# A change to a kernel

A Trainium2 kernel in Tile. Each change is traced through the code before it is run; then its result is given, and at the end why.

## The inputs

From the reference program:

~~~python
D_MODEL = 1024
BATCH = 1
SEQ = 1024
DEPTH = 1
DEC_BATCH = 1
DEC_SEQ = 256
PAST_LEN = 128
HEAD_DIM = 64
RWKV_HEADS = 8
RWKV_W = RWKV_HEADS * HEAD_DIM
ATT_Q_HEADS = 8
ATT_KV_HEADS = 2
ATT_GROUP = ATT_Q_HEADS // ATT_KV_HEADS
ATT_W = ATT_Q_HEADS * HEAD_DIM
ATT_KV_W = ATT_KV_HEADS * HEAD_DIM
N_DIRS = 2
D_DECAY_LORA = 64
D_AAA_LORA = 64
D_GATE_LORA = 128
D_FF = 2816
GRID_W = 64
ROPE_THETA = 10000.0
ROPE_AXIS_DIM = HEAD_DIM // 2
Q_BLOCK = 128
NORM_EPS = 1e-6
LNX_EPS = 64e-5
L2_EPS = 1e-12
RWKV_SIZES = [RWKV_W, RWKV_W, RWKV_W, N_DIRS * D_DECAY_LORA, N_DIRS * D_AAA_LORA, D_GATE_LORA]
RWKV_COLS = sum(RWKV_SIZES)
ATT_SIZES = [ATT_W, ATT_KV_W, ATT_KV_W]
ATT_COLS = sum(ATT_SIZES)
GATE_COLS = 2 * D_MODEL
N_IN_COLS = RWKV_COLS + ATT_COLS + GATE_COLS
kernel_name = "hybrid_rwkv7_axial_gqa_encoder"
_drawn_inputs = setup_inputs
def setup_inputs(seed: int = 0) -> dict:
    key = jax.random.key(seed)
    ks = jax.random.split(key, 24)
    f32 = jnp.float32
    L = DEPTH
    nrm = lambda k, shape, s: jax.random.normal(k, shape, f32) * s
    return {
        "x_prompt": jax.random.normal(ks[0], (BATCH, SEQ, D_MODEL), f32),
        "x_sample": jax.random.normal(ks[1], (DEC_BATCH, DEC_SEQ, D_MODEL), f32),
        "norm_g": 1.0 + nrm(ks[2], (L, 6, D_MODEL), 0.05),
        "ffn_w_gate": nrm(ks[3], (L, 2, D_MODEL, D_FF), D_MODEL ** -0.5),
        "ffn_w_up": nrm(ks[4], (L, 2, D_MODEL, D_FF), D_MODEL ** -0.5),
        "ffn_w_down": nrm(ks[5], (L, 2, D_FF, D_MODEL), D_FF ** -0.5),
        "w_in": nrm(ks[6], (L, D_MODEL, N_IN_COLS), D_MODEL ** -0.5),
        "mu_shift": jax.random.uniform(ks[7], (L, RWKV_COLS), f32, 0.1, 0.9),
        "w0": nrm(ks[8], (L, N_DIRS, RWKV_W), 0.5),
        "w_lora_up": nrm(ks[9], (L, N_DIRS, D_DECAY_LORA, RWKV_W), 0.1 * D_DECAY_LORA ** -0.5),
        "a0": nrm(ks[10], (L, N_DIRS, RWKV_W), 0.5),
        "a_lora_up": nrm(ks[11], (L, N_DIRS, D_AAA_LORA, RWKV_W), 0.1 * D_AAA_LORA ** -0.5),
        "g_lora_up": nrm(ks[12], (L, D_GATE_LORA, RWKV_W), D_GATE_LORA ** -0.5),
        "k_k": 0.85 + nrm(ks[13], (L, RWKV_W), 0.05),
        "k_a": 1.0 + nrm(ks[14], (L, RWKV_W), 0.05),
        "r_k": nrm(ks[15], (L, RWKV_HEADS, HEAD_DIM), 0.1),
        "lnx_w": 1.0 + nrm(ks[16], (L, RWKV_W), 0.05),
        "lnx_b": nrm(ks[17], (L, RWKV_W), 0.01),
        "qk_norm_g": 1.0 + nrm(ks[18], (L, 2, HEAD_DIM), 0.05),
        "w_branch_a": nrm(ks[19], (L, RWKV_W, D_MODEL), RWKV_W ** -0.5),
        "w_branch_b": nrm(ks[20], (L, ATT_W, D_MODEL), ATT_W ** -0.5),
        "b_gate": nrm(ks[21], (L, 2, D_MODEL), 0.01),
        "w_out": nrm(ks[22], (L, D_MODEL, D_MODEL), D_MODEL ** -0.5),
    }
def setup_inputs(seed=0):
    import zlib
    import numpy as np
    out = dict(_drawn_inputs(seed))
    spreads = {}
    factors = {'w_lora_up': 6.85,
     'k_k': 163.792,
     'lnx_b': 29.989,
     'qk_norm_g': 6.263,
     'b_gate': 8.0,
     'a_lora_up': 5.31,
     'lnx_w': 3.365}
    for name, (base, spread) in spreads.items():
        noise = np.random.default_rng([zlib.crc32(name.encode()), seed]).standard_normal(out[name].shape)
        drawn = base * np.exp(spread * noise) if base else spread * noise
        out[name] = __import__('jax').numpy.asarray(drawn.astype(out[name].dtype))
    for name, factor in factors.items():
        out[name] = (out[name] * factor).astype(out[name].dtype)
    return out
~~~

## The kernel

This version passes the check below. Parts that the changes do not touch are left out, as marked.

~~~python
import contextlib
import itertools
import numpy as np
import concourse.bass as bass
from concourse import mybir
F32 = mybir.dt.float32
F32R = mybir.dt.float32r
F16 = mybir.dt.float16
BF16 = mybir.dt.bfloat16
I32 = mybir.dt.int32
AF = mybir.ActivationFunctionType
ALU = mybir.AluOpType
AX = mybir.AxisListType
PSUM = bass.MemoryType.PSUM
DRAM = bass.MemoryType.DRAM
D = 1024
NT = 1280
KD = 8
TT = 10
DFF = 2816
NF = 22
CH = [(0, 512), (512, 512), (1024, 256)]
ORD = [t for c, n in CH for t in range(c // 128, (c + n) // 128)]
FCH = [(c, 256) for c in range(0, NT, 256)]
# ... lines 25 to 33 stand in the diff
    def __init__(self, tc, I, O):
        self.tc, self.nc, self.I, self.O = tc, tc.nc, I, O
        self.ready = None
    def consts(self, pool):
        nc = self.nc
        self.junk = pool.tile([128, D], BF16, name="junk")
        self.epsc = pool.tile([128, 1], F32, name="epsc")
        nc.vector.memset(self.epsc, EPS)
        self.eps4 = pool.tile([128, 1], F32, name="eps4")
        nc.vector.memset(self.eps4, 4 * EPS)
        nc.scalar.activation(out=self.junk[:, 0:1], in_=self.epsc, func=AF.Sqrt)
    def loads(self, pool):
        nc, I = self.nc, self.I
        self.ident = pool.tile([128, 128], F32, name="ident")
        nc.sync.dma_start(out=self.ident, in_=I["c_ident"])
        self.par = pool.tile([128, I["par"].shape[1]], F32, name="par")
        nc.sync.dma_start(out=self.par, in_=I["par"])
    def halves(self, pool):
        self.parh = pool.tile([128, self.I["par"].shape[1]], F32, name="parh")
        self.nc.vector.tensor_scalar(out=self.parh, in0=self.par, scalar1=0.5, scalar2=None, op0=ALU.mult)
    def xin(self, t):
        return self.I["x_prompt"][t * 128:(t + 1) * 128] if t < 8 else self.I["x_sample"][(t - 8) * 128:(t - 7) * 128]
    def yout(self, t):
        return self.O["y_prompt"][t * 128:(t + 1) * 128] if t < 8 else self.O["y_sample"][(t - 8) * 128:(t - 7) * 128]
    def rstd(self, st, src, half=False, dve=None):
        nc = self.nc
        ss = st.tile([128, 1], F32, name="ss")
        if isinstance(src, list):
            s2 = st.tile([128, 2], F32, name="s2")
            for i, x in enumerate(src):
                nc.scalar.activation(out=self.junk[:, :D // 2], in_=x, func=AF.Square, accum_out=s2[:, i:i + 1])
            nc.vector.tensor_tensor(out=ss, in0=s2[:, 0:1], in1=s2[:, 1:2], op=ALU.add)
        elif dve is not None:
            nc.vector.scalar_tensor_tensor(out=dve, in0=src, scalar=1.0, in1=src, op0=ALU.mult, op1=ALU.mult, accum_out=ss)
        else:
            nc.scalar.activation(out=self.junk, in_=src, func=AF.Square, accum_out=ss)
        sd = st.tile([128, 1], F32, name="sd")
        if half:
            nc.scalar.activation(out=sd, in_=ss, func=AF.Sqrt, scale=4.0 / D, bias=self.eps4)
        else:
            nc.scalar.activation(out=sd, in_=ss, func=AF.Sqrt, scale=1.0 / D, bias=self.epsc)
        r = st.tile([128, 1], F32, name="r")
        nc.vector.reciprocal(r, sd)
        return r
    def htile(self, ci):
        n = CH[ci][1]
        return self.hp.tile([128, 2, KD, n], F32R, name="hT", tag=f"h{n}")
    def split(self, dst_h, dst_l, src, half=False):
        if half:
            self.nc.scalar.mul(dst_h, src, 0.5)
            self.nc.vector.scalar_tensor_tensor(out=dst_l, in0=src, scalar=0.5, in1=dst_h.bitcast(F32), op0=ALU.mult, op1=ALU.subtract)
        else:
            self.nc.scalar.copy(dst_h, src)
            self.nc.vector.tensor_tensor(out=dst_l, in0=src, in1=dst_h.bitcast(F32), op=ALU.subtract)
    def wtile(self, src, width=D, half=False):
        if self.ready:
            got, self.ready = self.ready, None
            return got
        raw = self.wp.tile([128, width], F32, name="wraw")
        self.nc.sync.dma_start(out=raw, in_=src)
        h = self.wp.tile([128, width], F32R, name="whi")
        l = self.wp.tile([128, width], F32R, name="wlo")
        self.split(h, l, raw, half)
        return h, l
    def projT(self, ps, wh, wl, hT, tag, emit):
        nc = self.nc
        for ci, (c0, n) in enumerate(CH):
            p = ps.tile([128, 512], F32, name="pp", tag=tag)
            h = hT[ci]
            i = 0
            for k in range(KD):
                ks = slice(k * 128, k * 128 + 128)
                for a, b in ((wh, 0), (wh, 1), (wl, 0)):
                    nc.tensor.matmul(p[:, :n], lhsT=a[:, ks], rhs=h[:, b, k], start=i == 0, stop=i == 23)
                    i += 1
            emit(ci, p)
    def slot(self, c, k):
        if c in ("B11", "B21"):
            return self.hA[:, 4 * (c == "B21") + k]
        i = 5 * k + ("B22", "T3", "T1", "T2", "T4").index(c)
        if i < 8:
            return self.hB[:, i]
        if 12 <= i < 16:
            return self.hE[:, i - 12]
# ... lines 118 to 128 stand in the diff
        for j, (x, dg) in enumerate(xs):
            o, i = p[:, j * 128:(j + 1) * 128], x[:, k * 128:(k + 1) * 128]
            if dg is None:
                self.nc.tensor.transpose(o, i, self.ident)
            else:
                self.nc.tensor.matmul(o, lhsT=i, rhs=dg, start=True, stop=True)
    def hilo(self, h, l, p, gk):
        nc = self.nc
        nc.scalar.activation(out=h, in_=p, func=AF.Copy, scale=gk)
        nc.vector.scalar_tensor_tensor(out=l, in0=p, scalar=gk, in1=h.bitcast(F32), op0=ALU.mult, op1=ALU.subtract)
    def first_chunk(self, ps, xs, gcol):
        for k in range(KD):
            p = ps.tile([128, 512], F32, name="ptr", tag="mm")
# ... lines 142 to 184 stand in the diff
        pool, tag = self.ring[i]
        o = pool.tile([128, 2, 512], F32R, name="op", tag=tag)
        self.split(o[:, 0, :n], o[:, 1, :n], src)
        return o
    def blocks(self, W, w, which):
        out = {}
        for n in which:
            out[n] = W.tile([128, 512], F32, name="w2", tag="w2")
            c = 512 * (int(n[2]) - 1)
            self.nc.sync.dma_start(out=out[n], in_=w[int(n[1]) - 1][:, c:c + 512])
        return out
    def prod(self, out, o, rhs, start, stop):
        i = 0
        for k in range(4):
            ks = slice(k * 128, k * 128 + 128)
            for a, b in ((0, 0), (0, 1), (1, 0)):
                self.nc.tensor.matmul(out, lhsT=o[:, a, ks], rhs=rhs(k, b), start=start and i == 0, stop=stop and i == 11, skip_group_check=True)
# ... lines 202 to 209 stand in the diff
            if j == 0:
                nc.scalar.activation(out=sg[i][:, s], in_=p, func=AF.Silu)
            else:
                nc.vector.tensor_tensor(out=sg[i][:, s], in0=sg[i][:, s], in1=p, op=ALU.mult)
        mm = lambda name: ps.tile([128, 512], F32, name=name, tag="mm")
        X, T = bank or (mm("X"), mm("T"))
        A = self.blocks(W, w, ("A11", "A12", "A21", "A22"))
        x1 = W.tile([128, 512], F32, name="x1", tag="x1")
        o = self.opr(A["A11"])
        self.prod(X, o, comb("B11"), True, True)
        nc.scalar.copy(x1, X)
        self.prod(T[:, :256], o, tail(0), True, False)
        o = self.opr(A["A12"])
        self.prod(T[:, :256], o, tail(1), False, True)
        direct(0, slice(1024, NT), T[:, :256])
        self.prod(X, o, comb("B21"), False, True)
        direct(0, slice(0, 512), X)
        o = self.opr(A["A21"])
        self.prod(T[:, 256:], o, tail(0), True, False)
        if early:
            o = self.opr(A["A22"])
            self.prod(T[:, 256:], o, tail(1), False, True)
# ... lines 232 to 242 stand in the diff
        nc.vector.tensor_tensor(out=u, in0=x1, in1=Y, op=ALU.add)
        self.prod(Z, self.opr(S["S1"]), comb("T1"), True, True)
        p5 = sc("p5")
        nc.scalar.copy(p5, Z)
        self.prod(V, self.opr(S["S3"]), comb("T3"), True, True)
        v = sc("v")
        nc.vector.tensor_tensor(out=v, in0=u, in1=V, op=ALU.add)
        self.prod(Z, self.opr(S["S4"]), comb("B22"), False, True)
        c12 = sg[0][:, 512:1024] if j == 0 else x1
        nc.vector.tensor_tensor(out=c12, in0=u, in1=Z, op=ALU.add)
        if j == 0:
            nc.scalar.activation(out=c12, in_=c12, func=AF.Silu)
        else:
            nc.vector.tensor_tensor(out=sg[0][:, 512:1024], in0=sg[0][:, 512:1024], in1=c12, op=ALU.mult)
        o = self.opr(A["A22"])
        if not early:
            self.prod(T[:, 256:], o, tail(1), False, True)
            direct(1, slice(1024, NT), T[:, 256:])
        self.prod(V, o, comb("T4"), False, True)
        c21, c22 = (sg[1][:, 0:512], sg[1][:, 512:1024]) if j == 0 else (u, v)
        nc.vector.tensor_tensor(out=c22, in0=v, in1=p5, op=ALU.add)
        nc.vector.tensor_tensor(out=c21, in0=u, in1=V, op=ALU.add)
        if j == 0:
            nc.scalar.activation(out=sg[1][:, 0:1024], in_=sg[1][:, 0:1024], func=AF.Silu)
# ... lines 267 to 274 stand in the diff
                for p in parts:
                    next(p)
# ... lines 277 to 317 stand in the diff
            wh, wl = self.wtile(wgate[i])
            o = W.tile([128, NT], F32, name="go", tag="t5")
            def eg(ci, p):
                c0, n = CH[ci]
                nc.scalar.activation(out=o[:, c0:c0 + n], in_=p[:, :n], func=AF.Tanh, scale=0.5, bias=self.parh[:, bg + i:bg + i + 1])
            self.projT(ps, wh, wl, hT, "gu", eg)
            nc.sync.dma_start(out=gate_d[i], in_=o)
            yield
        return (piece(i) for i in range(16))
    @staticmethod
    def pipeline(pieces):
        last = None
        for p in pieces:
            next(p)
            if last is not None:
                for _ in last:
                    pass
            last = p
            yield 1
        for _ in last:
            pass
    def head_rstd(self, W, ps, tag, sq, ones, first, keep=None):
        nc = self.nc
        p = ps.tile([128, TT, 2], F32, name="phs", tag=tag)
        for t in range(TT):
            nc.tensor.matmul(p[:, t], lhsT=sq[:, t * 128:t * 128 + 128], rhs=ones[:, 0:65:64], start=True, stop=True)
# ... lines 344 to 354 left out
        for _ in range(4):
# ... lines 356 to 371 left out
    def bcast_row(self, pool, src, name, n=D):
# ... lines 373 to 385 left out
def rwkv_consts():
    i = np.arange(64)
    lo = (i[:, None] > i[None]).astype(np.float32)
# ... lines 389 to 391 left out
    gb = np.concatenate([lo, lo + eye], 1)
# ... lines 393 to 409 left out
class Bufs:
    def __init__(self, pool, n, more=None):
        self.pool, self.n, self.more = pool, n, more
    def tile(self, shape, dt, name, tag=None):
        tag = tag or name
        if self.more and tag in self.more.n:
            return self.more.tile(shape, dt, name, tag)
        return self.pool.tile(shape, dt, name=name, tag=tag, bufs=self.n.get(tag, 1))
# ... lines 418 to 438 left out
class Rwkv:
    NB, PK, LAG, NAR, AHEAD, NI = 7, 1, 2, 8, 1, 4
    HP, BP = (0, 2), (1, 3)
    def __init__(self, kk, cp):
        self.k, self.nc = kk, kk.nc
        nc, I = self.nc, kk.I
# ... lines 445 to 475 left out
    def prep_weights(self, q, W):
        nc, I = self.nc, self.k.I
        qs = slice(q * 128, q * 128 + 128)
        raw = W.tile([128, 2, 2, 128], F32, name="lraw", tag="sao")
# ... lines 480 to 482 left out
        hi = W.tile([128, 2, 2, 128], F32R, name="lhi")
        nc.scalar.copy(hi, raw)
        lo = W.tile([128, 2, 2, 128], F32R, name="llo")
# ... lines 486 to 492 left out
    def loop_consts(self, ep, cp):
        nc, I, kk = self.nc, self.k.I, self.k
# ... lines 495 to 511 left out
        for i in range(self.NAR):
            ar = (ep if i < 2 else cp).tile([128, 4, 2, 2, 64], F32, name=f"AR{i}")
# ... lines 514 to 521 left out
    def pad_copy(self, pad, ci, p):
        c0, n = CH[ci]
# ... lines 524 to 533 left out
    def half(self, name, i):
        c = PCOL[name] + i
        return self.k.parh[:, c:c + 1]
# ... lines 537 to 554 left out
        out = WO.tile([128, NT], F32, name="xs", tag=tag)
# ... lines 556 to 591 left out
    def prep(self, q, got, ci, W, ps):
        nc = self.nc
        c0, n = FCH[ci]
        cs, cc = slice(c0, c0 + n), slice(c0 // 64, (c0 + n) // 64)
        m = n // 64
        hi, lo, gup = got["w"]
# ... lines 598 to 617 left out
        for d in range(2):
# ... lines 619 to 635 left out
            AR = W.tile([128, m, 2, 64], F32, name="ar", tag="ak")
# ... lines 637 to 639 left out
            BK = W.tile([128, m, 2, 64], F32, name="bk", tag="ak")
# ... lines 641 to 666 left out
        for _ in self.k.head_rstd(W, ps, tag, sq, self.bo, lambda v, p: nc.vector.tensor_scalar(
                out=v, in0=p, scalar1=1e-24, scalar2=None, op0=ALU.max)):
            pass
        for c0, n in CH:
# ... lines 671 to 674 left out
    def fetch(self, pp, segs, W, out):
        nc, q = self.nc, pp["q"]
        for d, (sg, early) in enumerate(segs):
            cc = slice(4 * sg, 4 * sg + 4)
            AR = self.AR[self.ar_no % len(self.AR)]
# ... lines 680 to 686 left out
    def front(self, pp, sd, cf, cb, W, ps, TG, res):
# ... lines 688 to 694 left out
        for d in range(2):
            AR, BK = sd[d]
# ... lines 697 to 699 left out
        tr = ps.tile([128, 2, 128], F32, name="tr", tag=TG["x"])
# ... lines 701 to 717 left out
        TT_ = W.tile([128, 2, 128], F32, name="TT", tag="TT")
        res.update(gs=gs, BKt=BKt, UV=UV, TT=TT_, Bm=Bm, Bl=Bl)
# ... lines 720 to 750 left out
        nc.vector.scalar_tensor_tensor(out=ind["TT"], in0=tt[:, :, 1], scalar=2.0, in1=m, op0=ALU.mult, op1=ALU.add)
        yield
    def chain(self, pp, sd, st, cf, cb, ind, W, ps, TG, first, early):
# ... lines 754 to 756 left out
        S = st["S"]
# ... lines 758 to 783 left out
        for d in range(2):
            for h in range(2):
                hs = slice(64 * h, 64 * h + 64)
                nc.tensor.matmul(sp[hs, d], lhsT=BKt[:, d, hs], rhs=UV[:, d, hs], start=True, stop=True)
        yp = ps.tile([128, 2, 64], F32, name="yp", tag=TG["s"])
        for d in range(2):
            for x in range(1 if first else 2):
                for h in range(2):
                    hs = slice(64 * h, 64 * h + 64)
# ... lines 793 to 815 left out
        for c0, n in FCH:
# ... lines 817 to 827 left out
        for c0, n in FCH:
# ... lines 829 to 847 left out
    def run(self, W, ps, TG, emit):
        nc = self.nc
        steps, pairs = [], []
        for q in range(4):
            pp = dict(q=q)
            st = {"p": {"S": None}, "s": {"S": None}}
            for nm, base, n, j in (("p", 0, 16, 0), ("p", 0, 16, 1), ("s", 16, 4, 0), ("p", 0, 16, 2), ("p", 0, 16, 3)):
# ... lines 855 to 858 left out
                for i in range(4):
                    s = 4 * j + i
                    steps.append(dict(pair=pair, pp=pp, st=st[nm], cf=base + s, cb=base + n - 1 - s, first=s == 0, early=s < n // 2,
                                      last=False, n=len(steps)))
# ... lines 863 to 865 left out
        packs, done = [], set()
# ... lines 867 to 869 left out
        while chain_n < NS or bg:
            tick += 1
            for i in range(self.NI):
# ... lines 873 to 880 left out
                if slots[i] is None and packs and packs[0][1] + self.LAG <= tick and (tick + i) % 2 == 0:
                    n, _ = packs.pop(0)
# ... lines 883 to 918 left out
def att_consts():
    out = []
    for T in (1024, 256):
# ... lines 922 to 925 left out
        cs, sn = np.cos(ang), np.sin(ang)
# ... lines 927 to 929 left out
class Att:
# ... lines 931 to 940 left out
    def columns(self, W, ps, bo, hT, watt, qT, kT, Vt):
        nc, k = self.nc, self.k
        def piece(i):
            wh, wl = k.wtile(watt[i])
            x = W.tile([128, NT], F32, name="qk", tag="t5")
            def ev(ci, p):
                c0, n = CH[ci]
# ... lines 948 to 959 left out
            hi = W.tile([128, NT], F32R, name="qsq", tag="t5")
            sq = hi.bitcast(F32)
# ... lines 962 to 989 left out
    def run(self, W, st, ps, qT, kT, Vt, emit):
        nc, k = self.nc, self.k
        for b0, T in ((0, 1024), (1024, 256)):
            nk = T // 128
            for kv in range(2):
                kt = W.tile([128, 2, 1024], F32R, name="kt", tag="kt")
                nc.sync.dma_start(out=kt.bitcast(F32)[:, :, :T], in_=kT[:, 2 * kv:2 * kv + 2, b0:b0 + T])
                for hh in range(4):
# ... lines 998 to 1000 left out
                    for qb in range(T // 256):
# ... lines 1002 to 1004 left out
                            s = ps.tile([128, 1024], F32, name="sc", tag="sc")
# ... lines 1006 to 1029 left out
                        last = []
                        for kb in range(0, nk, 2):
# ... lines 1032 to 1037 left out
                            nc.scalar.copy(ph, p)
                            nc.vector.tensor_tensor(out=pl, in0=p, in1=ph.bitcast(F32), op=ALU.subtract)
                            last.append((kb, (ph, pl)))
                            if len(last) > VD:
                                values(*last.pop(0))
                        for x in last:
                            values(*x)
                        bt = W.tile([64, 256], F32, name="bt", tag="bt")
                        nc.scalar.copy(bt, o[64:128])
                        y = W.tile([64, 256], F32, name="yo", tag="yo")
                        nc.vector.tensor_tensor(out=y, in0=bt, in1=o[0:64], op=ALU.add)
                        emit(h, b0 + qb * 256, y)
                        yield
def build(tc, I, O):
    nc = tc.nc
    k = K(tc, I, O)
    with tc.tile_pool(name="cst", bufs=1) as cp, tc.tile_pool(name="dr", bufs=1, space=DRAM) as dr, \
            tc.tile_pool(name="st", bufs=4) as st:
        k.consts(cp)
        x1_d = dr.tile([NT, D], F32, name="x1_d")
        x2_d = dr.tile([NT, D], F32, name="x2_d")
        gate_d = dr.tile([16, 128, NT], F32, name="gate_d")
        qT = dr.tile([128, 8, NT], F32, name="qT_d")
        kT = dr.tile([128, 4, NT], F32, name="kT_d")
        mb_d = dr.tile([8, 128, NT], F32, name="mb_d")
# ... lines 1063 to 1075 stand in the diff
                    xt = {}
                    for t in PRE:
                        xt[t] = (k.xp if t < 8 else W).tile([128, D], F32, name="xt", tag="x" if t < 8 else "t5")
# ... lines 1079 to 1118 stand in the diff
                    W = Bufs(W0, {"t5": 3, "act": 2, "pad": 3})
                    ps = Bufs(ps, {"gu": 2})
                    rw.stage_consts(W0)
                    def emit_b(h, t0, y):
                        nc.sync.dma_start(out=yb_d[h // 2, 64 * (h % 2):64 * (h % 2) + 64, t0:t0 + 256], in_=y)
                    with tc.tile_pool(name="WA", bufs=1) as WA, tc.tile_pool(name="psA", bufs=1, space=PSUM) as psA:
                        ps.more = Bufs(psA, {"dn": 6})
                        at.consts(WA)
                        for _ in k.pipeline(at.columns(Bufs(WA, {"t5": 6}), ps, rw.bo, hT, I["watt"], qT, kT, Vt)):
                            pass
                    with tc.tile_pool(name="WB", bufs=1) as WB, tc.tile_pool(name="psB", bufs=1, space=PSUM) as psB:
                        ps.more = Bufs(psB, PSB)
                        WB = Bufs(WB, WBB)
                        att = at.run(WB, st, ps, qT, kT, Vt, emit_b)
                        gates = k.gates(W, ps, hT, I["wgate"], gate_d)
                        dense = itertools.chain(rw.low(W, ps, hT, I["wrw"]), itertools.islice(gates, 16 - NG))
                        for _ in k.pipeline(dense):
                            for _ in range(AB):
                                with tc.high_priority(offset=AP):
                                    next(att, 0)
                        for _ in att:
                            pass
                    with tc.tile_pool(name="WP", bufs=1) as WP, tc.tile_pool(name="psP", bufs=1, space=PSUM) as psP:
                        ps.more = Bufs(psP, PSP)
                        rw.prep_consts(WP, vp)
                        rw.columns(W, Bufs(WP, WPB), ps, hT, I["wrw"], gates)
        def branch(br, src, wblk, W, ps, emit, WY):
            w, ys = k.wtile(wblk[0], 512, True), []
            for c0, n in FCH:
                y = WY.tile([128, 2, 4, n], F32R, name="yT", tag="yT")
                raw = WY.tile([128, 4, n], F32, name="yr", tag="yr")
# ... lines 1150 to 1169 left out
        right, early = contextlib.ExitStack(), contextlib.ExitStack()
        k.wp = right.enter_context(tc.tile_pool(name="wp", bufs=2, side="right"))
        WD = Bufs(early.enter_context(tc.tile_pool(name="WD", bufs=1, side="right")), {"yT": 5, "g": NGD, "yr": 1})
        psD = early.enter_context(tc.tile_pool(name="psD", bufs=1, space=PSUM))
        with tc.tile_pool(name="E", bufs=1) as E, tc.tile_pool(name="W", bufs=1) as W0, tc.tile_pool(name="ps", bufs=1, space=PSUM) as ps:
            rw.loop_consts(E, W0)
            rw.run(Bufs(W0, RWB), Bufs(ps, RPB), {"g": "g", "i": "i", "z": "z", "s": "s", "x": "s", "f": "s"}, emit_a)
        late, xp = contextlib.ExitStack(), contextlib.ExitStack()
        with tc.tile_pool(name="hp", bufs=1) as hp:
            k.hp = Bufs(hp, {"h512": 2, "h256": 1})
            mT = [k.htile(ci) for ci in range(3)]
            with right:
# ... lines 1182 to 1185 left out
                with tc.tile_pool(name="WF", bufs=1) as WF, tc.tile_pool(name="psF", bufs=3, space=PSUM) as ps:
                    WF = Bufs(WF, WFB)
# ... lines 1188 to 1191 left out
                    for _ in branch(1, yb_d, I["wbb"], WD, lambda dt, ci: psD if dt < BD or ci == 0 else ps, emit_mb, WD):
                        pass
                early.close()
                with tc.tile_pool(name="W", bufs=1) as W0, tc.tile_pool(name="ps", bufs=4, space=PSUM) as ps:
                    W = Bufs(W0, {"g": NGA, "m": 3})
                    def emit_m(dt, ci, c0, n, g):
                        mb = W.tile([128, n], F32, name="mb", tag="m")
                        nc.sync.dma_start(out=mb, in_=mb_d[dt][:, c0:c0 + n])
                        nc.vector.tensor_tensor(out=g, in0=g, in1=mb, op=ALU.add)
                        ms = slice(c0 % 512, c0 % 512 + n)
                        k.split(mT[c0 // 512][:, 0, dt, ms], mT[c0 // 512][:, 1, dt, ms], g)
                    br_a = branch(0, ya_d, I["wba"], W, lambda dt, ci: ps, emit_m, YA)
                    next(br_a)
                    wo = []
                    def out_w(pool, hf):
                        w_ = pool.tile([128, 2, KD, 512], F32R, name=f"wo{hf}")
                        wo.append(w_)
                        for kk in range(KD):
                            raw = k.wp.tile([128, 512], F32, name="wraw")
                            nc.sync.dma_start(out=raw, in_=I["w_out"][kk * 128:kk * 128 + 128, 512 * hf:512 * hf + 512])
                            k.split(w_[:, 0, kk], w_[:, 1, kk], raw)
                            yield
                    first = out_w(right.enter_context(tc.tile_pool(name="wo", bufs=1, side="right")), 0)
                    for _ in br_a:
                        next(first, 0)
# ... lines 1217 to 1223 stand in the diff
                    for _ in out_w(W0, 1):
                        pass
                    gb = k.bcast_row(W0, I["ng"][3], "gb")
                    xt = {}
                    def out_tile(t):
                        ts = slice(t * 128, t * 128 + 128)
                        y = W.tile([128, D], F32, name="wo", tag="y4")
                        ci = next(i for i, (c, n) in enumerate(CH) if c <= t * 128 < c + n)
                        m, mo = mT[ci], t * 128 - CH[ci][0]
                        pp = []
                        for hf in range(2):
                            p = ps.tile([128, 512], F32, name="po", tag="mm")
                            pp.append(p)
                            i = 0
                            for kk in range(KD):
                                for a, b in ((0, 0), (0, 1), (1, 0)):
                                    nc.tensor.matmul(p, lhsT=m[:, a, kk, mo:mo + 128], rhs=wo[hf][:, b, kk], start=i == 0, stop=i == 23)
                                    i += 1
                            hs = slice(hf * 512, hf * 512 + 512)
                            nc.vector.tensor_tensor(out=y[:, hs], in0=p, in1=gb[:, hs], op=ALU.mult)
                        r = k.rstd(st, pp)
                        x = k.xp.tile([128, D], F32, name="xt", tag="x")
                        nc.sync.dma_start(out=x, in_=x1_d[ts])
                        nc.vector.scalar_tensor_tensor(out=y, in0=y, scalar=r, in1=x, op0=ALU.mult, op1=ALU.add)
                        nc.sync.dma_start(out=x2_d[ts], in_=y)
                        nc.scalar.activation(out=x, in_=y, func=AF.Copy, scale=k.rstd(st, y))
                        xt[t] = (x, None)
                    for i, t in enumerate(PRE):
                        out_tile(t)
                        if i == 5:
                            k.hA = k.hp.tile([128, 8, 2, 512], F32R, name="hA", tag="h512")
                            k.first_chunk(ps, [xt[t] for t in range(4)], 16)
                        if i == 7:
                            hT = k.htile(2)
                            k.plain_chunk(ps, [xt[t] for t in (8, 9)], 16, hT, 256)
            with tc.tile_pool(name="wp", bufs=2, side="right") as k.wp, tc.tile_pool(name="W", bufs=1, side="right") as W0:
                k.ring = [(k.wp, t) for t in ("wraw", "whi", "wlo")] * 2
                k.nop = 0
                W = Bufs(W0, FB)
                with xp, tc.tile_pool(name="EX", bufs=1) as EX:
                    k.hE = EX.tile([128, 4, 2, 512], F32R, name="hE")
# ... lines 1265 to 1279 stand in the diff
    v = {n: np.asarray(a) for n, a in v.items()}
    def cols(a):
        return np.asarray(a).reshape(-1, 128).T
    def blocks(w):
        m, n = w.shape[0] // 128, w.shape[1] // 128
        return w.reshape(m, 128, n, 128).transpose(2, 1, 0, 3).reshape(n, 128, m * 128)
    ng = v["norm_g"][0]
    gm, lv, bo = rwkv_consts()
    rope = att_consts()
    w_in = v["w_in"][0]
    o = {
        "x_prompt": v["x_prompt"][0], "x_sample": v["x_sample"][0],
# ... lines 1292 to 1294 left out
        "wgu": np.stack([np.stack([blocks(v["ffn_w_gate"][0, i]), blocks(v["ffn_w_up"][0, i])], 1) for i in range(2)]),
        "wd": v["ffn_w_down"][0],
        "wrw": blocks(w_in[:, :1920]), "watt": blocks(w_in[:, 1920:2688]), "wgate": blocks(w_in[:, 2688:]),
# ... lines 1298 to 1303 left out
def kernel(**inputs):
# ... lines 1305 to 1309 left out
    I = {n: nc.dram_tensor(n, a.shape, mybir.dt.from_np(a.dtype), kind="ExternalInput").ap() for n, a in arrays.items()}
# ... lines 1311 to 1315 left out
~~~

## The check

Each version is built for the chip and then run in the instruction-level simulator with its race detector on. The run must end, and the outputs must be finite and agree with the reference within bounds. A version can fail by a data race, a semaphore race, a deadlock, NaN or inf, wrong values, a read of memory that it has not written, or a refusal by the build. The simulator fills memory that was never written with NaN and refuses most reads of bytes that still belong to an earlier tile. Tile gives a tile its slot at its first write; tiles of one tag take their slots in the order in which the code first writes them, while other ready work may be reordered; a deadlock over slots is found when the kernel is built. The race detector takes semaphore waits and drains, with what follows from them, as order. Queue order serves between TensorE's matmuls and transposes, except in the row-tile case below; on another engine it does not order a compute instruction's write after an earlier compute instruction's read, whatever the distance. It also counts as data races, when nothing orders them, two engines on one PSUM bank and 32-partition quadrant, reads included; two matmuls from different row tiles of one tiling mode into one bank and quadrant; and two Pool instructions in which different Q7 cores both read or both write the same 16 partitions, the cores being counted from each operand's start partition. A wait on an engine's compute instruction covers its earlier compute instructions. Most reads of SBUF or PSUM bytes last written under another tensor's name are refused, padding included.

## Change 1, to the kernel above

~~~diff
--- before.py
+++ after.py
@@ -25,9 +25,16 @@
 EPS = 1e-6
 AB = 4
 AP = 300
-FB = {"t5": 3, "w2": 8, "sc": 5, "x1": 2, "dg": 6}
-YB = {"y": 8, "op": 3}
-GRP = ((0, 1, 2, 3), (4, 5, 6, 7), (8, 9))
+FB = {"t5": 3, "w2": 7, "sc": 6, "x1": 2}
+FP = {"mm": 6, "tr": 2}
+YB = {"y": 10, "dg": 6}
+NH = NF // 2
+TH = TT // 2
+HT = NT // 2
+LAST = 3
+AB7 = ("A11", "A12", "S2", "S1", "S4", "S3", "A22")
+DOWN = (("X", (("A11", "B11"), ("A12", "B21"))), ("Y", (("S2", "T2"),)), ("Z", (("S1", "T1"), ("S4", "B22"))),
+        ("V", (("S3", "T3"), ("A22", "T4"))))
 PRE = (0, 1, 2, 3, 8, 9, 4, 5, 6, 7)
 DV = (1, 4, 7)
 class K:
@@ -118,11 +125,8 @@
         if i not in self.late:
             self.late[i] = self.xp.tile([128, 2, 512], F32R, name="hX", tag="x")
         return self.late[i]
-    def xsrc(self, W, st, x, normed, dve=False):
-        if normed:
-            return x, None
-        sq = W.tile([128, D], BF16, name="sq", tag="t5") if dve else None
-        dg = W.tile([128, 128], F32, name="dg", tag="dg")
+    def factor(self, W, st, x, dg, dve=False):
+        sq = W.tile([128, D], BF16, name="sq", tag="sc") if dve else None
         self.nc.scalar.activation(out=dg, in_=self.ident, func=AF.Copy, scale=self.rstd(st, x, dve=sq))
         return x, dg
     def turn(self, p, xs, k):
@@ -142,43 +146,46 @@
             self.turn(p, xs, k)
             o = self.slot("B21" if k >= 4 else "B11", k % 4)
             self.hilo(o[:, 0], o[:, 1], p, self.par[:, gcol + k:gcol + k + 1])
-    def plain_chunk(self, ps, xs, gcol, h, n):
+    def plain_chunk(self, ps, xs, gcol, h, n, tag="mm"):
         for k in range(KD):
-            p = ps.tile([128, 512], F32, name="ptr", tag="mm")
+            p = ps.tile([128, 512], F32, name="ptr", tag=tag)
             self.turn(p, xs, k)
             self.hilo(h[:, 0, k], h[:, 1, k], p[:, :n], self.par[:, gcol + k:gcol + k + 1])
     def second_chunk(self, W, ps, xs, gcol):
         nc = self.nc
         for k in range(4):
             p12 = ps.tile([128, 512], F32, name="ptr", tag="mm")
-            p22 = ps.tile([128, 512], F32, name="ptr", tag="mm")
+            p22 = ps.tile([128, 512], F32, name="ptr", tag="tr")
             self.turn(p12, xs, k)
             self.turn(p22, xs, k + 4)
             g0, g4 = (self.par[:, gcol + j:gcol + j + 1] for j in (k, k + 4))
             o = self.slot("B22", k)
             self.hilo(o[:, 0], o[:, 1], p22, g4)
-            b12 = W.tile([128, 512], F32, name="b12", tag="sc")
+            b12 = self.scr(W, "b12")
             nc.scalar.activation(out=b12, in_=p12, func=AF.Copy, scale=g0)
-            t3 = W.tile([128, 512], F32, name="t3", tag="sc")
+            t3 = self.scr(W, "t3")
             nc.vector.scalar_tensor_tensor(out=t3, in0=p22, scalar=g4, in1=b12, op0=ALU.mult, op1=ALU.subtract)
             o = self.slot("T3", k)
             self.split(o[:, 0], o[:, 1], t3)
             o = self.slot("B11", k).bitcast(F32)
-            t1 = W.tile([128, 512], F32, name="t1", tag="sc")
+            t1 = self.scr(W, "t1")
             nc.vector.tensor_tensor(out=t1, in0=o[:, 0], in1=o[:, 1], op=ALU.add)
             nc.vector.tensor_tensor(out=t1, in0=b12, in1=t1, op=ALU.subtract)
             o = self.slot("T1", k)
             self.split(o[:, 0], o[:, 1], t1)
-            t2 = W.tile([128, 512], F32, name="t2", tag="sc")
+            t2 = self.scr(W, "t2")
             nc.vector.scalar_tensor_tensor(out=t2, in0=p22, scalar=g4, in1=t1, op0=ALU.mult, op1=ALU.subtract)
             o = self.slot("T2", k)
             self.split(o[:, 0], o[:, 1], t2)
             o = self.slot("B21", k).bitcast(F32)
-            t4 = W.tile([128, 512], F32, name="t4", tag="sc")
+            t4 = self.scr(W, "t4")
             nc.vector.tensor_tensor(out=t4, in0=o[:, 0], in1=o[:, 1], op=ALU.add)
             nc.vector.tensor_tensor(out=t4, in0=t4, in1=t2, op=ALU.subtract)
             o = self.slot("T4", k)
             self.split(o[:, 0], o[:, 1], t4)
+    @staticmethod
+    def scr(W, name):
+        return W.tile([128, HT], F32, name=name, tag="sc")[:, :512]
     def opr(self, src, n=512):
         i = self.nop % len(self.ring)
         self.nop += 1
@@ -202,8 +209,8 @@
                 i += 1
     def columns2(self, W, ps, wgu, f, j, sg, hT, bank=None, early=False):
         nc = self.nc
-        w = (wgu[f, j], wgu[f + 1, j])
-        sc = lambda name: W.tile([128, 512], F32, name=name, tag="sc")
+        w = (wgu[f, j], wgu[f + NH, j])
+        sc = lambda name: self.scr(W, name)
         comb = lambda c: (lambda k, b: self.slot(c, k)[:, b])
         tail = lambda half: (lambda k, b: hT[:, b, 4 * half + k])
         def direct(i, s, p):
@@ -232,11 +239,11 @@
             direct(1, slice(1024, NT), T[:, 256:])
             yield
             A = self.blocks(W, w, ("A11", "A12", "A21", "A22"))
-        S = {n: W.tile([128, 512], F32, name="w2", tag="w2") for n in ("S1", "S2", "S3", "S4")}
-        for n, a, b, op in (("S1", "A21", "A22", ALU.add), ("S2", "S1", "A11", ALU.subtract), ("S3", "A11", "A21", ALU.subtract),
-                            ("S4", "A12", "S2", ALU.subtract)):
-            get = lambda x: S[x] if x in S else A[x]
-            nc.vector.tensor_tensor(out=S[n], in0=get(a), in1=get(b), op=op)
+        S = {"S1": W.tile([128, 512], F32, name="w2", tag="w2"), "S3": A["A21"], "S2": A["A11"], "S4": A["A12"]}
+        nc.vector.tensor_tensor(out=S["S1"], in0=A["A21"], in1=A["A22"], op=ALU.add)
+        nc.vector.tensor_tensor(out=S["S3"], in0=A["A11"], in1=A["A21"], op=ALU.subtract)
+        nc.vector.tensor_tensor(out=S["S2"], in0=S["S1"], in1=A["A11"], op=ALU.subtract)
+        nc.vector.tensor_tensor(out=S["S4"], in0=A["A12"], in1=S["S2"], op=ALU.subtract)
         Y, Z, V = mm("Y"), mm("Z"), mm("V")
         self.prod(Y, self.opr(S["S2"]), comb("T2"), True, True)
         u = sc("u")
@@ -267,8 +274,9 @@
         else:
             for s, c in ((slice(0, 512), c21), (slice(512, 1024), c22)):
                 nc.vector.tensor_tensor(out=sg[1][:, s], in0=sg[1][:, s], in1=c, op=ALU.mult)
-    def gate_up(self, W, ps, wgu, a_d, hT, bank):
-        for f in range(0, NF, 2):
+    def gate_up(self, W, ps, wgu, wd, a_d, t_d, hT, bank):
+        nc = self.nc
+        for f in range(NH):
             sg = [W.tile([128, NT], F32, name="sg", tag="t5") for _ in range(2)]
             parts = [self.columns2(W, ps, wgu, f, j, sg, hT, bank if f == j == 0 else None, f == 0) for j in range(2)]
             if f == 0:
@@ -277,41 +285,113 @@
             for p in parts:
                 for _ in p:
                     pass
-            for i in range(2):
-                self.nc.sync.dma_start(out=a_d[f + i], in_=sg[i])
-    def down(self, W, ps, wd, a_d, tiles):
-        nc, n = self.nc, 128 * len(tiles)
-        bk = [[ps.tile([128, 512], F32, name="pd", tag="mm") for _ in range(2)] for _ in tiles]
-        for f in range(NF):
-            tag = ("w2", "sc")[f % 2]
-            ar = W.tile([128, 512], F32, name="ar", tag=tag)
-            nc.sync.dma_start(out=ar[:, :n], in_=a_d[f][:, tiles[0] * 128:tiles[0] * 128 + n])
-            a = self.opr(ar[:, :n], n)
-            d = []
-            for hf in range(2):
-                raw = W.tile([128, 512], F32, name="draw", tag=tag)
-                nc.sync.dma_start(out=raw, in_=wd[f * 128:(f + 1) * 128, hf * 512:hf * 512 + 512])
-                d.append(self.opr(raw))
-            for i in range(len(tiles)):
-                ts = slice(i * 128, i * 128 + 128)
-                for hf in range(2):
-                    for m, (x, y) in enumerate(((0, 0), (0, 1), (1, 0))):
-                        nc.tensor.matmul(bk[i][hf], lhsT=a[:, x, ts], rhs=d[hf][:, y], start=f == 0 and m == 0, stop=f == NF - 1 and m == 2)
-        return bk
-    def ends(self, W, WY, st, bk, tiles, gb, xres, put):
-        nc, ys = self.nc, []
-        for i, t in enumerate(tiles):
-            y = WY.tile([128, D], F32, name="y", tag="y")
-            for hf in range(2):
-                hs = slice(hf * 512, hf * 512 + 512)
-                nc.vector.tensor_tensor(out=y[:, hs], in0=bk[i][hf], in1=gb[:, hs], op=ALU.mult)
-            ys.append((y, self.rstd(st, bk[i], True)))
-        for t, (y, r) in zip(tiles, ys):
-            x = W.tile([128, D], F32, name="xr", tag="t5")
+            B = [W.tile([128, 512], F32, name="w2", tag="w2") for _ in range(4)]
+            for i, (fb, c) in enumerate(((f, 0), (f, 512), (f + NH, 0), (f + NH, 512))):
+                nc.sync.dma_start(out=B[i], in_=wd[fb * 128:fb * 128 + 128, c:c + 512])
+            b11, b12, b21, b22 = B
+            for o, x, y in ((b11, b12, b11), (b12, b22, b12), (b22, b22, b11), (b21, b21, b22)):
+                nc.vector.tensor_tensor(out=o, in0=x, in1=y, op=ALU.subtract)
+            for n, o in (("T1", b11), ("T3", b12), ("T2", b22), ("T4", b21)):
+                nc.sync.dma_start(out=t_d[int(n[1]) - 1, f], in_=o)
+            a11, a21, a12, a22 = (x[:, h:h + HT] for x in sg for h in (0, HT))
+            s1, s2, s4 = (W.tile([128, HT], F32, name=n, tag="sc") for n in ("s1", "s2", "s4"))
+            nc.vector.tensor_tensor(out=s1, in0=a21, in1=a22, op=ALU.add)
+            nc.vector.tensor_tensor(out=a21, in0=a11, in1=a21, op=ALU.subtract)
+            nc.vector.tensor_tensor(out=s2, in0=s1, in1=a11, op=ALU.subtract)
+            nc.vector.tensor_tensor(out=s4, in0=a12, in1=s2, op=ALU.subtract)
+            for n, o in (("A11", a11), ("A12", a12), ("S2", s2), ("S1", s1), ("S4", s4), ("S3", a21), ("A22", a22)):
+                nc.sync.dma_start(out=a_d[AB7.index(n), f], in_=o)
+    def down(self, W, WY, st, ps, wd, a_d, t_d, gb, xres, put, after):
+        nc = self.nc
+        sr = self.hp.tile([128, 6, 2, HT], F32R, name="sr", tag="h512")
+        uv = self.hp.tile([128, 3, TH, 512], F32, name="uv", tag="h512")
+        u, p5, v = (uv[:, i] for i in range(3))
+        xr = self.hp.tile([128, 4, D], F32, name="xr", tag="h256")
+        s2 = WY.tile([128, TT, 2], F32, name="s2")
+        ys = [None] * TT
+        lo, hi = slice(0, 512), slice(512, 1024)
+        def half(t, h, src):
+            hs = (lo, hi)[h]
+            y = ys[t][:, hs]
+            nc.scalar.activation(out=self.junk[:, :512], in_=src, func=AF.Square, accum_out=s2[:, t, h:h + 1])
+            nc.vector.tensor_tensor(out=y, in0=src, in1=gb[:, hs], op=ALU.mult)
+        def end(t):
+            x = xr[:, t % 4]
             nc.sync.dma_start(out=x, in_=xres(t))
-            nc.vector.scalar_tensor_tensor(out=y, in0=y, scalar=r, in1=x, op0=ALU.mult, op1=ALU.add)
-            nc.sync.dma_start(out=put(t), in_=y)
-        return [y for y, _ in ys]
+            ss = st.tile([128, 1], F32, name="ss")
+            nc.vector.tensor_tensor(out=ss, in0=s2[:, t, 0:1], in1=s2[:, t, 1:2], op=ALU.add)
+            sd = st.tile([128, 1], F32, name="sd")
+            nc.scalar.activation(out=sd, in_=ss, func=AF.Sqrt, scale=4.0 / D, bias=self.eps4)
+            r = st.tile([128, 1], F32, name="r")
+            nc.vector.reciprocal(r, sd)
+            nc.vector.scalar_tensor_tensor(out=ys[t], in0=ys[t], scalar=r, in1=x, op0=ALU.mult, op1=ALU.add)
+            nc.sync.dma_start(out=put(t), in_=ys[t])
+        def block(n, small, sn, tn, f):
+            raw = W.tile([128, HT], F32, name="sraw", tag="sc")
+            nc.sync.dma_start(out=raw, in_=a_d[AB7.index(sn), f])
+            S = W.tile([128, 2, HT], F32R, name="sS", tag="t5") if small else sr[:, n % 6]
+            self.split(S[:, 0], S[:, 1], raw)
+            raw = W.tile([128, 512], F32, name="traw", tag="w2")
+            if tn[0] == "T":
+                nc.sync.dma_start(out=raw, in_=t_d[int(tn[1]) - 1, f])
+            else:
+                fb, c = f + NH * (tn[1] == "2"), 512 * (tn[2] == "2")
+                nc.sync.dma_start(out=raw, in_=wd[fb * 128:fb * 128 + 128, c:c + 512])
+            return S, self.opr(raw)
+        def mm(p, i, S, T, first, last):
+            ts = slice(i * 128, i * 128 + 128)
+            for m, (x, y) in enumerate(((0, 0), (0, 1), (1, 0))):
+                nc.tensor.matmul(p, lhsT=S[:, x, ts], rhs=T[:, y], start=first and m == 0, stop=last and m == 2, skip_group_check=True)
+        def done(bank, second, i, p):
+            t, w = i, TH + i
+            if bank == "X" and not second:
+                nc.scalar.copy(u[:, i], p)
+            elif bank == "X":
+                ys[t] = WY.tile([128, D], F32, name="y", tag="y")
+                half(t, 0, p)
+            elif bank == "Y":
+                nc.vector.tensor_tensor(out=u[:, i], in0=u[:, i], in1=p, op=ALU.add)
+            elif bank == "Z" and not second:
+                nc.scalar.copy(p5[:, i], p)
+            elif bank == "Z":
+                y = ys[t][:, hi]
+                nc.vector.tensor_tensor(out=y, in0=u[:, i], in1=p, op=ALU.add)
+                half(t, 1, y)
+                end(t)
+            elif not second:
+                ys[w] = WY.tile([128, D], F32, name="y", tag="y")
+                y = ys[w][:, hi]
+                nc.vector.tensor_tensor(out=v[:, i], in0=u[:, i], in1=p, op=ALU.add)
+                nc.vector.tensor_tensor(out=y, in0=v[:, i], in1=p5[:, i], op=ALU.add)
+                half(w, 1, y)
+            else:
+                y = ys[w][:, lo]
+                nc.vector.tensor_tensor(out=y, in0=u[:, i], in1=p, op=ALU.add)
+                half(w, 0, y)
+                end(w)
+        n = 0
+        for bank, prods in DOWN:
+            bk = [ps.tile([128, 512], F32, name="pd", tag="mm") for _ in range(TH)]
+            for j, (sn, tn) in enumerate(prods):
+                final = bank == "V" and j == 1
+                kept = []
+                for f in range(NH):
+                    S, T = block(n, bank == "V", sn, tn, f)
+                    n += 1
+                    if final and f >= NH - LAST:
+                        kept.append((f, S, T))
+                        continue
+                    for i in range(TH):
+                        mm(bk[i], i, S, T, j == f == 0, f == NH - 1)
+                        if f == NH - 1:
+                            done(bank, j, i, bk[i])
+                for i in range(TH if kept else 0):
+                    for f, S, T in kept:
+                        mm(bk[i], i, S, T, False, f == NH - 1)
+                    done(bank, j, i, bk[i])
+                    after(TH + i, ys)
+                if j == len(prods) - 1 - (bank == "V"):
+                    after(bank, ys)
     def gates(self, W, ps, hT, wgate, gate_d):
         nc, bg = self.nc, PCOL["b_gate"]
         def piece(i):
@@ -1063,13 +1143,14 @@
         ya_d = dr.tile([4, 128, NT], F32, name="ya_d")
         yb_d = dr.tile([4, 128, NT], F32, name="yb_d")
         xs = dr_tiles(dr)
-        a_d = dr.tile([NF, 128, NT], F32, name="a_d")
+        a_d = dr.tile([7, NH, 128, HT], F32, name="a_d")
+        t_d = dr.tile([4, NH, 128, 512], F32, name="t_d")
         with tc.tile_pool(name="hp", bufs=1, side="right") as hp, tc.tile_pool(name="wp", bufs=2, side="right") as k.wp:
             k.hp = Bufs(hp, {"h512": 2, "h256": 1})
             k.ring = [(k.wp, t) for t in ("wraw", "whi", "wlo")] * 2
             k.nop = 0
-            with tc.tile_pool(name="W", bufs=1, side="right") as W0, tc.tile_pool(name="ps", bufs=8, space=PSUM) as ps:
-                W = Bufs(W0, FB)
+            with tc.tile_pool(name="W", bufs=1, side="right") as W0, tc.tile_pool(name="ps", bufs=1, space=PSUM) as ps:
+                W, ps = Bufs(W0, FB), Bufs(ps, FP)
                 with tc.tile_pool(name="X", bufs=1) as XP:
                     k.xp, k.late = Bufs(XP, {"x": 8}), {}
                     k.hE = XP.tile([128, 4, 2, 512], F32R, name="hE")
@@ -1079,40 +1160,45 @@
                         nc.sync.dma_start(out=xt[t], in_=k.xin(t))
                         if t == 0:
                             k.loads(cp)
-                    src = lambda ts: [k.xsrc(W, st, xt[t], False, PRE.index(t) in DV) for t in ts]
+                    dg = W.tile([128, TT, 128], F32, name="dg", tag="t5")
+                    src = {t: k.factor(W, st, xt[t], dg[:, t], i in DV) for i, t in enumerate(PRE)}
                     k.hA = k.hp.tile([128, 8, 2, 512], F32R, name="hA", tag="h512")
-                    k.first_chunk(ps, src(range(4)), 0)
+                    k.first_chunk(ps, [src[t] for t in range(4)], 0)
                     k.halves(cp)
                     rw = Rwkv(k, cp)
                     at = Att(k, cp)
                     rw.xs = xs
                     hT = k.htile(2)
-                    k.plain_chunk(ps, src((8, 9)), 0, hT, 256)
+                    k.plain_chunk(ps, [src[t] for t in (8, 9)], 0, hT, 256)
                     bank = [ps.tile([128, 512], F32, name=n, tag="mm") for n in "XT"]
                     k.hB = k.hp.tile([128, 8, 2, 512], F32R, name="hB", tag="h512")
-                    k.second_chunk(W, ps, src(range(4, 8)), 0)
-                    k.gate_up(W, ps, I["wgu"][0], a_d, hT, bank)
+                    k.second_chunk(W, ps, [src[t] for t in range(4, 8)], 0)
+                    k.gate_up(W, ps, I["wgu"][0], I["wd"][0], a_d, t_d, hT, bank)
                 with tc.tile_pool(name="Y", bufs=1) as W2:
                     WY = Bufs(W2, YB)
-                    k.ring = k.ring + [(WY, "op")] * 3
-                    k.nop = 0
                     gb = k.bcast_row(W2, I["ng"][1], "gb")
-                    hT, ys = [], {}
+                    hT, src = [], {}
+                    def factors(ts, ys):
+                        for t in ts:
+                            src[t] = k.factor(W, st, ys[t], WY.tile([128, 128], F32, name="dg", tag="dg"), t % 2)
                     def norm2(ci):
                         c0, n = CH[ci]
                         h = k.htile(ci)
-                        k.plain_chunk(ps, [k.xsrc(W, st, ys[t], False) for t in range(c0 // 128, (c0 + n) // 128)], 8, h, n)
+                        k.plain_chunk(ps, [src[t] for t in range(c0 // 128, (c0 + n) // 128)], 8, h, n, "tr")
                         hT.append(h)
-                    for i, ts in enumerate(GRP):
-                        bk = k.down(W, ps, I["wd"][0], a_d, ts)
-                        if i == 2:
+                    def after(at, ys):
+                        if at == "Z":
+                            factors(range(TH), ys)
+                        elif at == "V":
+                            norm2(0)
+                        elif at in range(TH, TT):
+                            factors((at,), ys)
+                        if at == 8:
                             norm2(1)
-                        y = k.ends(W, WY, st, bk, ts, gb, k.xin, lambda t: x1_d[t * 128:(t + 1) * 128])
-                        ys.update(zip(ts, y))
-                        if i == 1:
-                            norm2(0)
-                    k.ready = k.wtile(I["watt"][5])
-                    norm2(2)
+                        if at == 9:
+                            k.ready = k.wtile(I["watt"][5])
+                            norm2(2)
+                    k.down(W, WY, st, ps, I["wd"][0], a_d, t_d, gb, k.xin, lambda t: x1_d[t * 128:(t + 1) * 128], after)
             with tc.tile_pool(name="vp", bufs=1) as vp:
                 Vt = vp.tile([128, TT, 2, 2, 64], F32R, name="Vt", tag="Vt")
                 with tc.tile_pool(name="W", bufs=1) as W0, tc.tile_pool(name="ps", bufs=1, space=PSUM) as ps:
@@ -1217,7 +1303,7 @@
                     for _ in first:
                         pass
                 ya.close()
-                ps = late.enter_context(tc.tile_pool(name="ps", bufs=8, space=PSUM))
+                ps = Bufs(late.enter_context(tc.tile_pool(name="ps", bufs=1, space=PSUM)), FP)
                 k.xp, k.late = Bufs(xp.enter_context(tc.tile_pool(name="X", bufs=1)), {"x": 8}), {}
                 with tc.tile_pool(name="W", bufs=1) as W0:
                     W = Bufs(W0, {"y4": Y4})
@@ -1265,15 +1351,11 @@
                     bank = [ps.tile([128, 512], F32, name=n, tag="mm") for n in "XT"]
                     k.hB = k.hp.tile([128, 8, 2, 512], F32R, name="hB", tag="h512")
                     k.second_chunk(W, ps, [xt[t] for t in range(4, 8)], 16)
-                    k.gate_up(W, ps, I["wgu"][1], a_d, hT, bank)
+                    k.gate_up(W, ps, I["wgu"][1], I["wd"][1], a_d, t_d, hT, bank)
                 with tc.tile_pool(name="Y", bufs=1) as W2:
                     WY = Bufs(W2, YB)
-                    k.ring = k.ring + [(WY, "op")] * 3
-                    k.nop = 0
                     gb = k.bcast_row(W2, I["ng"][5], "gb")
-                    for ts in GRP:
-                        bk = k.down(W, ps, I["wd"][1], a_d, ts)
-                        k.ends(W, WY, st, bk, ts, gb, lambda t: x2_d[t * 128:(t + 1) * 128], k.yout)
+                    k.down(W, WY, st, ps, I["wd"][1], a_d, t_d, gb, lambda t: x2_d[t * 128:(t + 1) * 128], k.yout, lambda at, ys: None)
             late.close()
 def lay_out(v):
     f = np.float32
~~~

### Trace

1. The hunks, in order.
- Constants: w2 7, sc 6; PSUM `mm` 6 and `tr` 2; y 10, dg 6; NH=11, TH=5, HT=640.
- `factor` replaces `xsrc`; `sq` moves to tag sc.
- `plain_chunk` takes a tag; `p22` moves to `tr`; scratch becomes `scr`.
- `columns2` pairs f with f+11; the S blocks are computed in place.
- `gate_up` stores T blocks in `t_d` and seven A/S blocks in `a_d`.
- `down` is a Winograd product on `sr`, `uv` (h512), `xr` (h256), five `mm` banks.
- `build`: one `dg` tile in t5, `after` callbacks, the "op" ring slots removed; the second FFN likewise.

2. In-place S in `columns2`. S1=A21+A22; A21←A11−A21 (S3); A11←S1−A11 (S2); A12←A12−S2 (S4). Each source is read before it is overwritten. The earlier `opr` reads of A11, A12, A21 come first in the code, and Tile sets the semaphores on a tile's accesses. w2 live: four A blocks plus S1 = 5 of 7.

3. Algebra of `down`. T1=B12−B11 into b11; T3=B22−B12 into b12; b22←B22−T1=T2; b21←B21−T2=T4. The generator gives a11=sg0[:640], a21=sg0[640:], a12=sg1[:640], a22=sg1[640:], and sg1 is block f+11. C11=P1+A12·B21; u=P1+S2·T2; C12=u+S1·T1+S4·B22; C22=(u+S3·T3)+p5; C21=u+S3·T3+A22·T4. This is the same scheme as the passing `columns2`. `fb` and `c` pick the right B blocks.

4. PSUM accumulation. `start` is set only at `j == f == 0`, m=0, so the second product adds onto the first. The Trainium skill, "PSUM — Partial Sum Buffer", allows a synchronised read mid-group and says `last_mm` leaves the bits set. Each `bk[i]` is a whole bank of its own, so no `first_mm` clears another group.

5. `mm` slots with 6. `second_chunk`: X and T get their slots at first write, in `columns2`. f=0: X0, T0, X1, T1 are live, then Y, Z make 6. Does V block? X0's last use is `direct(0, slice(0, 512), X)` in the early part, and with `early` T0 also ends before the yield, so V has a slot. `down`: 5 banks live, and the next group takes each as `done` frees it. Total 6+2=8 banks.

6. t5 with 3 slots at start: xt[8], xt[9], dg. dg is last read in `second_chunk`, xt[8] and xt[9] in `plain_chunk`; none waits on sg. `sq` is 2048 B within sc's 2560 B.

7. sc with 6: in `gate_up`, s1, s2, s4 follow u, p5, v, all finished. dg with 6: `factors(range(5))` takes 5, tile 5 takes the sixth. `norm2(0)` is traced at `after("V")` (j == 0), freeing 0–3 for tiles 6, 7, 8; `norm2(1)` at 8 frees more. ys: 10 tiles in 10 slots.

8. h512 with 2 slots. `sr` and `uv` take the slots of hA and hB. `norm2(0)` needs one at `after("V")`. V uses `small`, so `sr` is last read in Z (n up to 54), and h takes that slot. `norm2(1)` at `after(8)` needs the slot of `uv`. Is `uv` free by then? `done("V", 1, 4)` reads `u[:, 4]` and is traced after `after(8)`: `nc.vector.tensor_tensor(out=y, in0=u[:, i], in1=p, op=ALU.add)`.

9. Does that read depend on `norm2(1)`? Its inputs are bk[4] (three kept blocks on TensorE), `u` and ys[9]. The kept S tiles fill t5's 3 slots and the kept T tiles 3 ring entries; all are written before the i loop. The matmuls for i=4 need no `tr` bank and no h tile. In trace order the `hilo` writes of h stand before the read on VectorE, but Tile gives a slot at first write and may move other ready work ahead. So the i=4 matmuls and `done` can be issued while `hilo` waits, with two `tr` banks filled. The `uv` release also needs only `u` reads and earlier p5/v reads. No tag-order constraint joins them: `end(9)` writes `ss`, `sd`, `r` in st after those of `factor(8)`, which come before `norm2(1)` and do not wait on it. `half` uses `junk` and `s2`, which `plain_chunk` does not touch. No cycle forms here.

10. h256 with 1 slot. `xr` follows hT of the first stage, which is done. `norm2(2)` at 9 needs it after `end(9)`, traced earlier. `k.wtile` takes wraw/whi/wlo slots of `wp` (2 each); the kept T tiles are consumed by the i=4 matmuls already traced.

11. Ring of 6 in `opr`: kept f=8,9,10 take three consecutive entries, one per tag, each with 2 slots, so all three are live at once without a wait. `sr[:, n % 6]` is rewritten six blocks later, ordered by Tile after the matmul reads.

12. Written before read. `s2[:, t, h]`: t<5 gets h=0 in X and h=1 in Z before `end(t)`; t≥5 gets h=1 then h=0 before `end(w)`. `xr[:, t % 4]` is loaded in `end`. `p5` and `u` are copied before use; `v` is written before its read. All 7×11 `a_d` and 4×11 `t_d` blocks are stored in `gate_up`. `half(t, 1, y)` squares y before the in-place multiply by gb; the ScalarE read precedes the VectorE write on a tracked tile. `factors(range(TH))` runs at j=1 of Z, after `end(0..4)`. In `build`'s `after`, `at in range(TH, TT)` with a string is false. `src[4..7]` exist by `at == 8`, `src[8], src[9]` by 9; hT appends in order 0, 1, 2.

13. Legality. Each VectorE op has at most one PSUM input; lhsT `S[:, x, ts]` is F32R, 128 columns, i up to 4 ends at 640. `uv` is F32 and not a matmul operand. `dve=sq` with `t % 2` reuses the existing path.

14. SBUF. `sr` 30720 B and `uv` 30720 B fit h512's 32768; `xr` 16384 equals h256. W before: w2 16384, sc 10240, dg 3072 = 29696; after: 14336+15360 = 29696, equal. Y before: 32768+12288 = 45056; after: 40960+3072+s2 80 ≈ 44.1 KiB-class, 44112 B, smaller. dg at 5120 B and sS at 5120 B fit t5.

15. Second FFN PSUM: `out_tile` and `first_chunk` hold at most a few `mm` banks; `pp` holds 2 of 6.

16. Weighing. The algebra is right, space does not grow, and every new read has a writer. The riskiest access is h of `norm2(1)` taking the slot of `uv` while a later-traced read of `u[:, 4]` is pending; that read depends only on kept blocks written earlier, so reordering resolves it. A smaller risk is the added rounding from the Winograd sums, held down by the hi/lo `split`. The forecast is a pass, with a slot deadlock as the main alternative.

Verdict before the run: it passes the check (chance of passing: 72 in 100).

### Result

The version passed the check. It also gave the right result on a Trainium2 chip.

## Why change 1 passed

A near version read memory that it had not written, or went out of bounds:

~~~text
RuntimeError: Attempt to read data for sbuf tensor y_5548 (id: 648) accessed memory that's potentially conflicting with
  - hE_100 (line 1156, 
~~~

From that version to this one:

~~~diff
--- before.py
+++ after.py
@@ -391,5 +391,5 @@
                     done(bank, j, i, bk[i])
                     after(TH + i, ys)
-                if not final:
+                if j == len(prods) - 1 - (bank == "V"):
                     after(bank, ys)
     def gates(self, W, ps, hT, wgate, gate_d):
~~~

The most fragile place is the first whole-row read of a `y` tile, which `down` writes in two halves. For t below `TH`, `half(t, 0, p)` writes `lo` in the second X product. `hi` is first written in the second Z product, by `nc.vector.tensor_tensor(out=y, in0=u[:, i], in1=p, op=ALU.add)`. `after("Z")` runs `factors(range(TH), ys)`, and its `rstd` squares all 1024 columns.

`if j == len(prods) - 1 - (bank == "V"):` fires for Z only at j = 1, after `end(t)` for all five tiles. For V it fires at j = 0.

The near version's `if not final:` also fires at j = 0, for X (no effect in `after`) and for Z. At that point Z has only filled `p5`, so `hi` of `ys[0]` to `ys[4]` is unwritten.

The rule comes from the check: most reads of SBUF or PSUM bytes last written under another tensor's name are refused. The message names `y_5548` against `hE_100`. Pool "Y" likely took the space of the closed pool "X", which held `hE`. The reader is not named; it is likely the square in `rstd` under `factor`.

The j = 1 call would overwrite `src[t]`, so the early result is likely unused; the near version on a chip: not run.

The trace in hindsight. The forecast was right. Step 12 decided it: "`factors(range(TH))` runs at j=1 of Z, after `end(0..4)`". Step 16 ranked the `uv` slot as the riskiest access; the near version failed on the `y` read instead.

Step 16 is false in "space does not grow". Step 14's sums in bytes fit the first FFN, but its "44.1 KiB-class" is a slip: 44112 B is 43.1 KiB. The second never allocated `dg` in `W`, so its `w2` and `sc` go from 26624 to 29696 B.

Step 9 rested on a guess that Tile would issue the read of `u[:, 4]` ahead of the waiting `hilo`. The build found no deadlock and enough space, which settles both doubts for this version; the rounding stayed within bounds.

To carry over. When a change fills one tile in parts across several passes of a loop and hangs a callback on that loop, evaluate the callback's condition for every pass. Check that each column it reads has been written under that tile's name by then.
